# A change to a kernel

A Trainium2 kernel in raw Bass. Each change is traced through the code before it is run; then its result is given, and at the end why.

## The inputs

From the reference program:

~~~python
D_MODEL = 1024
BATCH = 1
SEQ = 512
DEPTH = 2
CHUNK = 64
N_META = 16
HEAD_DIM = 64
N_Q_HEADS = D_MODEL // HEAD_DIM
N_KV_HEADS = N_Q_HEADS // 4
GROUP = N_Q_HEADS // N_KV_HEADS
WINDOW = 128
WINDOW_CHUNKS = WINDOW // CHUNK
CONV_CH = D_MODEL
CONV_K = 31
D_FF = ((8 * D_MODEL // 3 + 127) // 128) * 128
Q_W = N_Q_HEADS * HEAD_DIM
KV_W = N_KV_HEADS * HEAD_DIM
P_IN = 2 * CONV_CH + Q_W + 2 * KV_W + 2 * D_MODEL
EPS = 1e-6
NEG = -1e30
kernel_name = "hybrid_conformer_swa_sink_meta"
_drawn_inputs = setup_inputs
def setup_inputs(seed: int = 0) -> dict:
    key = jax.random.key(seed)
    ks = jax.random.split(key, 24)
    nrm = lambda k, shape, s: jax.random.normal(k, shape, jnp.float32) * s
    gain = lambda k, shape: 1.0 + nrm(k, shape, 0.05)
    return {
        "x": nrm(ks[0], (BATCH, SEQ, D_MODEL), 1.0),
        "meta_tokens": nrm(ks[1], (N_META, D_MODEL), 1.0),
        "ffn1_norm": gain(ks[2], (DEPTH, D_MODEL)),
        "ffn1_w_in": nrm(ks[3], (DEPTH, D_MODEL, 2 * D_FF), D_MODEL ** -0.5),
        "ffn1_w_out": nrm(ks[4], (DEPTH, D_FF, D_MODEL), D_FF ** -0.5),
        "mix_norm": gain(ks[5], (DEPTH, D_MODEL)),
        "w_in": nrm(ks[6], (DEPTH, D_MODEL, P_IN), D_MODEL ** -0.5),
        "gate_bias": nrm(ks[7], (DEPTH, 2 * D_MODEL), 0.02),
        "conv_w": nrm(ks[8], (DEPTH, CONV_K, CONV_CH), CONV_K ** -0.5),
        "conv_b": nrm(ks[9], (DEPTH, CONV_CH), 0.02),
        "conv_ln_g": gain(ks[10], (DEPTH, CONV_CH)),
        "conv_ln_b": nrm(ks[11], (DEPTH, CONV_CH), 0.02),
        "conv_w_out": nrm(ks[12], (DEPTH, CONV_CH, D_MODEL), CONV_CH ** -0.5),
        "q_norm": gain(ks[13], (DEPTH, HEAD_DIM)),
        "k_norm": gain(ks[14], (DEPTH, HEAD_DIM)),
        "attn_sinks": nrm(ks[15], (DEPTH, N_Q_HEADS), 0.5),
        "attn_w_out": nrm(ks[16], (DEPTH, Q_W, D_MODEL), Q_W ** -0.5),
        "w_out": nrm(ks[17], (DEPTH, D_MODEL, D_MODEL), D_MODEL ** -0.5),
        "ffn2_norm": gain(ks[18], (DEPTH, D_MODEL)),
        "ffn2_w_in": nrm(ks[19], (DEPTH, D_MODEL, 2 * D_FF), D_MODEL ** -0.5),
        "ffn2_w_out": nrm(ks[20], (DEPTH, D_FF, D_MODEL), D_FF ** -0.5),
    }
def setup_inputs(seed=0):
    import zlib
    import numpy as np
    out = dict(_drawn_inputs(seed))
    spreads = {}
    factors = {'gate_bias': 8.0,
     'conv_b': 3.191,
     'conv_ln_b': 6.589,
     'q_norm': 8.0,
     'k_norm': 8.0,
     'attn_sinks': 8.0}
    for name, (base, spread) in spreads.items():
        noise = np.random.default_rng([zlib.crc32(name.encode()), seed]).standard_normal(out[name].shape)
        drawn = base * np.exp(spread * noise) if base else spread * noise
        out[name] = __import__('jax').numpy.asarray(drawn.astype(out[name].dtype))
    for name, factor in factors.items():
        out[name] = (out[name] * factor).astype(out[name].dtype)
    return out
~~~

## The kernel

This version passes the check below. Parts that the changes do not touch are left out, as marked.

~~~python
from contextlib import ExitStack
import concourse.bass as bass
from concourse import mybir
F32, F32R = mybir.dt.float32, mybir.dt.float32r
ACT = mybir.ActivationFunctionType
ALU = mybir.AluOpType
AX = mybir.AxisListType
P = 128
DEPTH, D, SEQ, META = 2, 1024, 512, 16
CHUNK, HD, CONV_K = 64, 64, 31
FF = 2816
NT = META + SEQ
NH = NT // 2
KD, KF = D // P, FF // P
KB = KF // 2
NQ, NKV = D // HD, D // HD // 4
GROUPS = NKV
NCH = SEQ // CHUNK
PAD = CHUNK - META
WIN = 2 * CHUNK
NEG = -1e30
EPS = 1e-6
O_B, O_Q = D, 2 * D
O_K = O_Q + NQ * HD
O_V = O_K + NKV * HD
O_GA = O_V + NKV * HD
O_GB = O_GA + D
R_FFN1, R_MIX, R_FFN2, R_CB, R_LG, R_LB, R_GA, R_GB, R_CW = range(9)
ROWS = R_CW + CONV_K
TB_GATE, TB_CONV = R_GA * DEPTH, R_CW * DEPTH
A, B, GA, GB = "a", "b", "ga", "gb"
FILL = [
    [(A, 0), (B, 0), (A, 1), (B, 1), (A, 2), (B, 2), (GA, 0), (GB, 0)],
    [(A, 3), (B, 3), (A, 4), (B, 4), (A, 5), (B, 5), (GA, 1), (GB, 1)],
    [(A, 6), (B, 6), (A, 7), (B, 7), (GA, 2), (GB, 2), (GA, 3), (GB, 3)],
    [(GA, 4), (GB, 4), (GA, 5), (GB, 5), (GA, 6), (GB, 6), (GA, 7), (GB, 7)],
]
CONSTS = 4
PAR, PAR_SINK = 16 * 10, 16 * 2
PRE = 2
GB_N = 11
TAPS = 7
U_SLOTS = 4
B_IN1, B_OUT1, B_MIX = 0, 2 * KF, 2 * KF + 2 * KD
B_ATT = B_MIX + GROUPS * GB_N
B_CONV, B_MO = B_ATT + KD, B_ATT + 2 * KD
B_IN2 = B_MO + KD
B_OUT2 = B_IN2 + 2 * KF
NBLK = B_OUT2 + 2 * KD
T_IN1, T_OUT1, T_MIX = 0, 2 * KF, 2 * KF + KD
T_ATT = T_MIX + GROUPS * GB_N
T_CONV, T_MO = T_ATT + KD, T_ATT + 2 * KD
T_IN2 = T_MO + KD
T_OUT2 = T_IN2 + 2 * KF
NOUT = T_OUT2 + KD
NPOS = 1 + NCH
SB = 3
NBAT = NPOS // SB
WK = WIN + META
NS = 2 * SB * WK
PW = max(NS, 3 * NT // 2)
MB = 2 * META
def tok0(pos):
    return 0 if pos == 0 else META + CHUNK * (pos - 1)
def npos(pos):
    return META if pos == 0 else CHUNK
def build(nc, x, meta_tokens, ffn1_norm, ffn1_w_in, ffn1_w_out, mix_norm, w_in, gate_bias, conv_w,
# ... lines 68 to 71 left out
    with ctx:
        def sb(name, shape, dt=F32, at=ctx):
            return at.enter_context(nc.sbuf_tensor(name, shape, dt))
        def sem(name):
            return ctx.enter_context(nc.semaphore(name))
# ... lines 77 to 82 left out
        ident, ones = sb("ident", [P, P]), sb("ones", [P, P])
# ... lines 84 to 108 left out
        ah, al = sb("ah", [P, KD, NT], F32R, mix), sb("al", [P, KD, NT], F32R, mix)
        cv = sb("cv", [P, KD, NT], at=mix)
# ... lines 111 to 124 left out
        done = ExitStack()
# ... lines 126 to 128 left out
        acc_m, sq_m = pflat[:, 0:NT], pflat[:, NT:3 * NT].rearrange("p (s n) -> p s n", s=2)
        qsq = pflat[:, 0:2 * NT].rearrange("p (n j) -> p n j", j=2)
        po = ctx.enter_context(nc.psum_tensor("po", [P, 4, 512], F32))
        pstat = ctx.enter_context(nc.psum_tensor("pstat", [P, 2, 512], F32))
        ptr = ctx.enter_context(nc.psum_tensor("ptr", [P, 512], F32))
        pov = ctx.enter_context(nc.psum_tensor("pov", [P, 512], F32))
# ... lines 135 to 137 left out
        def score_col(i, h):
            return (2 * i + h) // SB * 512 + (2 * i + h) % SB * WK
        def s_win(i):
            a, step = score_col(i, 0), score_col(i, 1) + META - score_col(i, 0)
            return sflat[:, a:a + 2 * step].rearrange("p (h n) -> p h n", h=2)[:, :, 0:WIN]
        def slot(s):
            return po[:, 2 * s:2 * s + 2, 0:NH]
        def two(ap):
            return ap.rearrange("p (h n) -> p h n", h=2)
        def two1(ap):
            return ap.rearrange("p k (h n) -> p (k h) n", h=2)
# ... lines 149 to 174 left out
        conv_step = sem("conv_step")
        den_step, lay0 = sem("den_step"), sem("lay0")
        ln_acc, ln_mu, ln_d, ln_sq, ln_var = (sem(f"ln_{n}") for n in ("acc", "mu", "d", "sq", "var"))
# ... lines 178 to 182 left out
        def blk(l, n):
            return l * NBLK + n
        def tile(l, n):
            return l * NOUT + n
        def norm(l, which):
            return l * 3 + which
        @block.sync
        def _(sp):
# ... lines 191 to 193 left out
            def load_block(l, n, s, halves):
                sp.wait_ge(lo_done, blk(l, n) + 1)
                for dst, src in halves:
                    sp.dma_start(dst, src).then_inc(raw_in[s], 16)
            def square(l, n, s, w, col, layer=None):
                src = rows(w)
                layer = l if layer is None else layer
                load_block(l, n, s, [
                    (raw[:, s, k:k + 4, :],
                     src[:, bass.ds(layer, 1), k:k + 4, bass.ds(col, P)].rearrange("p l k n -> p (l k) n"))
                    for k in (4, 0)])
            def ffn_pair(l, layer, n_in, w_i, t):
                square(l, n_in + 2 * t, 0, w_i, t * P, layer)
                square(l, n_in + 2 * t + 1, 1, w_i, t * P + FF, layer)
            def ffn_loads(l, n_in, n_out, w_i, w_o, start):
                with sp.Fori(start, KF) as t:
                    ffn_pair(l, l, n_in, w_i, t)
                src = rows(w_o)
                with sp.Fori(0, KD) as m:
                    for s in range(2):
                        load_block(l, n_out + 2 * m + s, s, [
                            (raw[:, s, a:b, :],
                             src[:, bass.ds(l, 1), s * KB + a:s * KB + b, bass.ds(m * P, P)]
                             .rearrange("p l k n -> p (l k) n"))
                            for a, b in ((0, 6), (6, KB))])
# ... lines 219 to 252 left out
        def _(pool):
            nc.gpsimd.memset(eps64[:, :], HD * EPS).then_inc(lo_done, 2)
            nc.gpsimd.memset(ident[:, :], 0.0).then_inc(const_done, 1)
            nc.gpsimd.memset(ones[:, :], 1.0).then_inc(const_done, 1)
            nc.gpsimd.memset(eps1[:, :], EPS).then_inc(const_done, 1)
            pool.wait_ge(const_done, 3)
            nc.gpsimd.affine_select(out=ident[:, :], in_=ident[:, :], compare_op=ALU.not_equal, fill=1.0,
                                    base=0, pattern=[[-1, P]], channel_multiplier=1).then_inc(const_done, 1)
            def lo(l, n, s, k):
                pool.wait_ge(hi_done, blk(l, n) + 1)
                nc.gpsimd.tensor_tensor(wl[:, s, 0:k, :], raw[:, s, 0:k, :],
                                        wh[:, s, 0:k, :].bitcast(F32), ALU.subtract).then_inc(lo_done, 1)
# ... lines 265 to 274 left out
        def _(act):
# ... lines 276 to 288 left out
            def hi(l, half, s, k):
                pair = l * (NBLK // 2) + half
                act.wait_ge(raw_in[s], pair * 32 + 32)
                act.wait_ge(blk_used, pair * 2 + s + 1)
                func(wh[:, s, 0:k, :], raw[:, s, 0:k, :], ACT.Copy).then_inc(hi_done, 1)
            def x_parts(l, which, m, s, gain):
                act.wait_ge(acc_done, norm(l, which) * (KD + 2) + m + 1)
                xm = resid[:, bass.ds(m, 1), :].rearrange("p k n -> p (k n)")
                func(xh[:, bass.ds(m, 1), :].rearrange("p k n -> p (k n)"), xm, ACT.Identity,
                     scale=gain).then_inc(x_hi, 1)
                func(sq_of(which)[:, s, :], xm, ACT.Square).then_inc(x_sq, 1)
            def sq_of(which):
                return sq_m if which == 2 else sq_f[:, :, :]
            def gain_of(row, m):
                if row is None:
                    return gnext[:, bass.ds(m, 1)]
                return lp[:, bass.ds(m, 1), row:row + 1].rearrange("p a b -> p (a b)")
            def std(l, which):
                act.wait_ge(stat_ready, norm(l, which) + 1)
                func(two(t0[:, :]), pstat[:, :, 0:NH], ACT.Sqrt, bias=eps1[:, :], scale=1.0 / D)\
                    .then_inc(std_ready, 1)
            def ffn_in(l, half, f, n_in, t_in, which, nxt):
                def step(t, first, last):
                    def hi_s(s):
                        hi(l, nxt[0] // 2 if last else half + t + 1, s, nxt[1] if last else KD)
                    if first:
                        std(l, which)
                    hi_s(0)
                    act.wait_ge(out_taken, tile(l, t_in) + 2 * t + 3)
                    func(t0[:, :], t0[:, :], ACT.Silu).then_inc(silu_done, 1)
                    hi_s(1)
                    act.wait_ge(out_taken, tile(l, t_in) + 2 * t + 4)
                    func(hh[:, bass.ds(t, 1), :].rearrange("p k n -> p (k n)"), t1[:, :], ACT.Copy)\
                        .then_inc(h_hi, 1)
# ... lines 323 to 325 left out
                step(KF - 1, False, True)
            def resid_out(l, half, t_out, which, row, nxt):
                lw, ww = (l, which) if which < 3 else (l + 1, 0)
                def step(i, last):
                    for j in range(2):
                        m = 2 * i + j
                        for s in range(2):
                            if last and j:
                                hi(l, nxt[0] // 2, s, nxt[1])
                            else:
                                hi(l, half + m + 1, s, KB)
                        x_out(m, j)
                def x_out(m, j):
                    act.wait_ge(out_taken, tile(l, t_out) + m + 3)
                    x_parts(lw, ww, m, j, gain_of(row, m))
# ... lines 341 to 348 left out
            def attn_exp(l, g, b, i):
                if i == 0:
                    act.wait_ge(m_ready, (l * GROUPS + g) * NBAT + b + 1)
                for h in range(2):
                    scale, bias = qrms[:, b * SB + i, h:h + 1], negm[:, i, h:h + 1]
                    at = (2 * i + h) * WK
                    func(pw[:, (b + 1) % 2, at:at + WK], sflat[:, score_col(i, h):score_col(i, h) + WK],
                         ACT.Exp, scale=scale, bias=bias, accum_out=psum[:, i, h:h + 1])
                if i == SB - 1:
                    func(sexp[:, :, :], sdif[:, :, :], ACT.Exp).then_inc(exp_done, 1)
            def take_pt(l, g, pos):
                n = (l * GROUPS + g) * NPOS + pos
                act.wait_ge(tr_ready, n + 1)
                act.wait_ge(pv_done, n + 1)
                if pos:
                    func(pt[:, :, :], ptr[:, 0:2 * P].rearrange("p (h n) -> p h n", h=2), ACT.Copy)
                func(ptm[:, :], ptr[0:MB, 2 * P:3 * P], ACT.Copy).then_inc(pt_ready, 1)
            def o_view(ap3, b):
                lo_, hi_ = tok0(b * SB), tok0(b * SB + SB - 1) + CHUNK
                return ap3[:, :, lo_:hi_], pov[:, 0:384].rearrange("p (j n) -> p j n", j=2)[:, :, 0:hi_ - lo_]
            def take_o(l, g, b):
                act.wait_ge(pv_done, (l * GROUPS + g) * NPOS + (b + 1) * SB + 1)
                dst, src = o_view(ah[:, 2 * g:2 * g + 2, :], b)
                func(dst, src, ACT.Copy).then_inc(o_hi, 1)
            def head_std(l, g):
                act.wait_ge(qk_stat, l * GROUPS + g + 1)
                func(qstd[:, :, :], qss, ACT.Sqrt, bias=eps64[:, :]).then_inc(qstd_ready, 1)
                func(two(t0[0:HD, :]), pstat[0:HD, :, 0:NH], ACT.Sqrt, bias=eps1[0:HD, :],
                     scale=1.0 / HD).then_inc(kstd_ready, 1)
                func(vw[:, :, :], ptr[:, :].rearrange("p (c d) -> p c d", d=HD), ACT.Copy)
                func(vm[0:META, 0:HD], pov[0:META, 64:64 + HD], ACT.Copy)
                func(vm[:, HD:P], pov[0:MB, 128:128 + HD], ACT.Copy).then_inc(v_ready, 1)
            def fill_tanh(l, g, i):
                kind, j = FILL[g][i - 3]
                if kind == A:
                    return
                act.wait_ge(out_taken, tile(l, T_MIX) + g * GB_N + i + 3)
                if kind == B:
                    func(t1[:, :], t1[:, :], ACT.Tanh, scale=0.5).then_inc(tanh_done, 1)
                else:
                    buf, row = (ga, R_GA) if kind == GA else (gb, R_GB)
                    func(buf[:, j, :], buf[:, j, :], ACT.Tanh, scale=0.5,
                         bias=lp[:, j, row:row + 1])
            def square_q(l, g, j):
                act.wait_ge(out_taken, tile(l, T_MIX) + g * GB_N + j + 3)
                func(qsq[:, :, j], qb[:, :, j], ACT.Square).then_inc(qsq_ready, 1)
            with act.Fori(0, DEPTH) as l:
# ... lines 396 to 402 left out
                    def h(i):
                        n = B_MIX + g * GB_N + i + 2
                        hi(l, n // 2, n % 2, KD)
# ... lines 406 to 455 left out
                g = GROUPS - 1
                for pos in (6, 7, 8):
                    take_pt(l, g, pos)
                take_o(l, g, 2)
                def block_hi(n):
                    hi(l, n // 2, n % 2, KD)
                for i in (2, 3, 4):
                    block_hi(B_ATT + i)
                for k in range(KD):
                    act.wait_ge(ln_d, l * KD + k + 1)
                    act.wait_ge(ln_acc, l * 2 * KD + KD + max(k - 1, 0))
                    func(sq_m[:, k % 2, :], cv[:, k, :], ACT.Square).then_inc(ln_sq, 1)
                block_hi(B_ATT + 5)
                block_hi(B_ATT + 6)
                act.wait_ge(ln_var, l + 1)
                func(two(t0[:, :]), pstat[:, :, 0:NH], ACT.Sqrt, bias=eps1[:, :], scale=1.0 / D)\
                    .then_inc(ln_std, 1)
                for k in range(KD):
                    act.wait_ge(ln_y, l * KD + k + 1)
                    func(cv[:, k, :], cv[:, k, :], ACT.Silu, scale=lp[:, k, R_LG:R_LG + 1],
                         bias=lp[:, k, R_LB:R_LB + 1]).then_inc(ln_silu, 1)
                    act.wait_ge(ln_silu, l * KD + k + 1)
                    func(xh[:, k, :], cv[:, k, :], ACT.Copy).then_inc(ln_hi, 1)
                    if k in (1, 4, 7):
                        block_hi(B_ATT + {1: 7, 4: 8, 7: 9}[k])
                for m in range(KD):
                    block_hi(B_CONV + 2 + m)
                    act.wait_ge(mg_sum, l * KD + m + 1)
                    func(mh[:, m, :], t1[:, :], ACT.Copy).then_inc(mg_hi, 1)
                _, x_out = resid_out(l, 0, T_MO, 2, R_FFN2, None)
                with act.Fori(0, KD // 2) as i:
# ... lines 487 to 495 left out
        def _(pe):
            mm, tr = nc.tensor.matmul, nc.tensor.transpose
            def products(l, n, s, out_slot, kt, mh_, ml_, first=True, last=True, before=None, mid=None,
                         k0=0, done=True):
                pe.wait_ge(lo_done, blk(l, n) + 3)
                for k in range(k0, kt):
                    if before:
                        before(k)
                    if mid and k == kt // 2:
                        mid()
                    for w, v, end in ((wh, mh_, False), (wh, ml_, False), (wl, mh_, True)):
                        for h in range(2):
                            ins = mm(po[:, 2 * out_slot + h, 0:NH], w[:, s, k, :],
                                     v[:, k, h * NH:(h + 1) * NH],
                                     start=first and k == 0 and w is wh and v is mh_,
                                     stop=last and k == kt - 1 and end, skip_group_check=True)
                if done:
                    ins.then_inc(blk_used, 1)
            def free(l, t):
                pe.wait_ge(out_taken, tile(l, t) + 1)
            def stat(l, which):
                acc = acc_m if which == 2 else acc_f[:, :]
                pe.wait_ge(acc_done, (norm(l, which) + 1) * (KD + 2))
                for h in range(2):
                    ins = mm(pstat[:, h, 0:NH], ones[:, :], acc[:, h * NH:(h + 1) * NH], start=True, stop=True)
                ins.then_inc(stat_ready, 1)
            def x_tile(l, which):
                return lambda k: pe.wait_ge(x_lo, norm(l, which) * KD + k + 1)
            def ffn_in(l, n_in, t_in, which):
                def step(t, first):
                    free(l, t_in + 2 * t)
                    products(l, n_in + 2 * t, 0, 0, KD, xh, xl, before=x_tile(l, which) if first else None,
                             mid=(lambda: stat(l, which)) if first else None)
                    free(l, t_in + 2 * t + 1)
                    products(l, n_in + 2 * t + 1, 1, 1, KD, xh, xl)
                step(0, True)
                with pe.Fori(1, KF) as t:
                    step(t, False)
            def ffn_out(l, f, n_out, t_out):
                def step(i, first):
                    for j in range(2):
                        free(l, t_out + 2 * i + j)
                        for s in range(2):
                            if first and j == 0:
                                pe.wait_ge(h_lo, (l * 2 + f) * KF + KB * (s + 1))
                            products(l, n_out + 4 * i + 2 * j + s, s, j, KB,
                                     hh[:, s * KB:(s + 1) * KB, :], hl[:, s * KB:(s + 1) * KB, :],
                                     first=s == 0, last=s == 1)
                step(0, True)
                with pe.Fori(1, KD // 2) as i:
                    step(i, False)
# ... lines 547 to 564 left out
            tr(ptr[:, 0:P], ident[:, :], ident[:, :]).then_inc(blk_used, 2)
            mm(ptr[:, 0:1], ident[:, :], ones[:, 0:1], start=True, stop=True).then_inc(pv_done, 1)
            def head_stats(l, g):
                pe.wait_ge(ksq_ready, l * GROUPS + g + 1)
# ... lines 569 to 581 left out
            def scores(l, g, b):
# ... lines 583 to 587 left out
                for i in range(SB):
# ... lines 589 to 604 left out
                    else:
                        ins = mm(sflat[:, score_col(i, 0) + WIN:score_col(i, 1) + META]
                                 .rearrange("p (h n) -> p h n", h=2), q, meta, start=True, stop=True)
                ins.then_inc(s_ready, 1)
            def turn(l, g, pos):
                n = (l * GROUPS + g) * NPOS + pos
                b, i = pos // SB, pos % SB
                pe.wait_ge(p_ready, (l * GROUPS + g) * NBAT + b + 1)
                pe.wait_ge(pt_ready, n + 1)
                if pos:
                    for h in range(2):
                        at = (2 * i + h) * WK + h * META
                        tr(ptr[:, h * P:(h + 1) * P], pw[:, (b + 1) % 2, at:at + WIN], ident[:, :])
                at = 2 * i * WK + WIN
                tr(ptr[0:MB, 2 * P:3 * P], pw[:, (b + 1) % 2, at:at + MB], ident[:, :])\
                    .then_inc(tr_ready, 1)
            def mix_values(l, g, pos):
# ... lines 622 to 633 left out
                mm(dst, vm[:, :], cut(ptm[:, :]), start=pos == 0, stop=True,
                   skip_group_check=True).then_inc(pv_done, 1)
            def mixer_in(l):
                for g in range(GROUPS):
                    T = lambda pos, gg=g: turn(l, gg, pos)
                    V = lambda pos, gg=g: mix_values(l, gg, pos)
                    S = lambda b, gg=g: scores(l, gg, b)
                    before = g - 1
                    def do(*steps):
                        return lambda: [f() for f in steps]
                    mids = {7: do(lambda: S(1)), 8: do(lambda: V(0), lambda: T(1)),
                            9: do(lambda: V(2), lambda: T(3)), 10: do(lambda: V(4), lambda: T(5))}
                    ends = {3: do(lambda: head_stats(l, g)), 5: do(lambda: S(0)), 7: do(lambda: T(0)),
                            8: do(lambda: V(1), lambda: T(2), lambda: S(2)),
                            9: do(lambda: V(3), lambda: T(4)), 10: do(lambda: V(5), lambda: T(6))}
                    if g:
                        mids[0] = do(lambda: V(6, before), lambda: T(7, before))
                        ends[0] = do(lambda: V(7, before), lambda: T(8, before))
                        mids[1] = do(lambda: V(8, before))
                    else:
                        mids[0] = do(lambda: stat(l, 1))
                    for i in range(GB_N):
                        n = g * GB_N + i
                        free(l, T_MIX + n)
                        products(l, B_MIX + n, n % 2, n % 2, KD, xh, xl, mid=mids.get(i),
                                 before=x_tile(l, 1) if n == 0 else None)
                        if i in ends:
                            ends[i]()
            def attn_out_start(l):
                g = GROUPS - 1
                V = lambda pos: mix_values(l, g, pos)
                T = lambda pos: turn(l, g, pos)
                for m in range(2):
                    free(l, T_ATT + m)
                    products(l, B_ATT + m, m, m, KD - 2, ah, al, last=False, done=False,
                             mid=(lambda: (V(6), T(7))) if m == 0 else (lambda: V(8)))
                    if m == 0:
                        V(7)
                        T(8)
                pe.wait_ge(o_lo, (l + 1) * GROUPS * NBAT + 1)
                for m in range(2):
                    products(l, B_ATT + m, m, m, KD, ah, al, first=False, k0=KD - 2)
            with pe.Fori(0, DEPTH) as l:
                ffn_in(l, B_IN1, T_IN1, 0)
                ffn_out(l, 0, B_OUT1, T_OUT1)
                mixer_in(l)
                attn_out_start(l)
                for m in range(2, KD):
                    free(l, T_ATT + m)
                    products(l, B_ATT + m, m % 2, m % 2, KD, ah, al)
                    if m == 2:
                        pe.wait_ge(ln_acc, l * 2 * KD + KD - 1)
                        for h in range(2):
                            ins = mm(pstat[:, h, 0:NH], ones[:, :], acc_m[:, h * NH:(h + 1) * NH],
                                     start=True, stop=True)
                        ins.then_inc(ln_mu, 1)
                    if m == 4:
                        pe.wait_ge(ln_acc, (l + 1) * 2 * KD)
                        for h in range(2):
                            ins = mm(pstat[:, h, 0:NH], ones[:, :], acc_m[:, h * NH:(h + 1) * NH],
                                     start=True, stop=True)
                        ins.then_inc(ln_var, 1)
                for m in range(KD):
                    free(l, T_CONV + m)
                    products(l, B_CONV + m, m % 2, m % 2, KD, xh, xl,
                             before=(lambda k: pe.wait_ge(ln_lo, l * KD + k + 1)) if m == 0 else None)
                for m in range(KD):
                    free(l, T_MO + m)
                    products(l, B_MO + m, m % 2, m % 2, KD, mh, ml,
                             before=(lambda k: pe.wait_ge(mg_lo, l * KD + k + 1)) if m == 0 else None)
                ffn_in(l, B_IN2, T_IN2, 2)
                ffn_out(l, 1, B_OUT2, T_OUT2)
            pe.wait_ge(out_taken, DEPTH * NOUT + 2)
            for i in range(4):
# ... lines 708 to 710 left out
                for k in range(KD):
                    ins = tr(po[:, 2 * s + k // 4, (k % 4) * P:(k % 4 + 1) * P],
                             resid[:, k, META + i * P:META + (i + 1) * P], ident[:, :])
                ins.then_inc(fin_tr, 1)
        @block.vector
        def _(dve):
            tt, ts, stt = nc.vector.tensor_tensor, nc.vector.tensor_scalar, nc.vector.scalar_tensor_tensor
            flat = lambda ap: ap.rearrange("p k n -> p (k n)")
            def at(ap, m):
                return flat(ap[:, bass.ds(m, 1), :])
# ... lines 721 to 737 left out
            def x_lo_part(l, which, m, s, gain):
                n = norm(l, which)
                sq, acc = (sq_m, acc_m) if which == 2 else (sq_f[:, :, :], acc_f[:, :])
                dve.wait_ge(x_hi, n * KD + m + 1)
                stt(at(xl, m), at(resid, m), gain, at(xh, m).bitcast(F32),
                    ALU.mult, ALU.subtract).then_inc(x_lo, 1)
                dve.wait_ge(x_sq, n * KD + m + 1)
                dve.wait_ge(acc_done, n * (KD + 2) + m + 2)
                tt(acc, acc, sq[:, s, :], ALU.add).then_inc(acc_done, 1)
            for k in range(KD):
                x_lo_part(0, 0, k, k % 2, prm[:, k, R_FFN1 * DEPTH:R_FFN1 * DEPTH + 1])
            nc.vector.memset(sdif[:, :, :], 0.0).then_inc(out_taken, 2)
            nc.vector.memset(smax[:, :, :], 0.0).then_inc(o_lo, 1)
            def ready(l, n):
                dve.wait_ge(blk_used, blk(l, n) + 3)
            def rms_of(l, which):
                dve.wait_ge(std_ready, norm(l, which) + 1)
                nc.vector.reciprocal(rms[:, :], t0[:, :]).then_inc(rms_ready, 1)
            def ffn_in(l, f, n_in, t_in, which):
                rms_of(l, which)
                def step(t):
                    n = (l * 2 + f) * KF + t
                    dve.wait_ge(rms_ready, norm(l, which) + 1)
                    ready(l, n_in + 2 * t)
                    tt(two(t0[:, :]), slot(0), two(rms[:, :]), ALU.mult).then_inc(out_taken, 1)
                    dve.wait_ge(silu_done, n + 1)
                    tt(t0[:, :], t0[:, :], rms[:, :], ALU.mult).then_inc(sr_done, 1)
                    ready(l, n_in + 2 * t + 1)
                    dve.wait_ge(sr_done, n + 1)
                    tt(two(t1[:, :]), slot(1), two(t0[:, :]), ALU.mult).then_inc(out_taken, 1)
                    dve.wait_ge(h_hi, n + 1)
                    tt(at(hl, t), t1[:, :], at(hh, t).bitcast(F32), ALU.subtract).then_inc(h_lo, 1)
                with dve.Fori(0, KF) as t:
                    step(t)
# ... lines 772 to 779 left out
                        stt(two(at(resid, m)), slot(s), 0.5, two(at(resid, m)), ALU.mult, ALU.add)\
                            .then_inc(out_taken, 1)
                        gain = gnext[:, bass.ds(m, 1)] if row is None else flat(
                            lp[:, bass.ds(m, 1), row:row + 1])
                        x_lo_part(lw, ww, m, s, gain)
            def taps(l, first, last):
                for n in range(first, last):
                    pair, r = divmod(n, 2 * CONV_K)
                    j, k = 2 * pair + r % 2, r // 2
                    u = ub[:, j % U_SLOTS, k:k + NT]
                    w = lp[:, j, R_CW + k:R_CW + k + 1]
                    if k == 0:
                        dve.wait_ge(u_ready, l * KD + j + 1)
                        ts(cv[:, j, :], u, w, lp[:, j, R_CB:R_CB + 1], ALU.mult, ALU.add).then_inc(conv_step, 1)
                    else:
                        dve.wait_ge(conv_step, l * KD * CONV_K + n - 1)
                        stt(cv[:, j, :], u, w, cv[:, j, :], ALU.mult, ALU.add).then_inc(conv_step, 1)
            def take(l, g, i):
                n = g * GB_N + i
                ready(l, B_MIX + n)
                if i < 2:
                    dst = qb[:, :, i]
                elif i == 2:
                    dst = kvp[:, PAD:]
                else:
                    kind, j = FILL[g][i - 3]
                    if kind == A:
                        if j >= U_SLOTS:
                            dve.wait_ge(conv_step, l * KD * CONV_K + ((j - U_SLOTS) // 2 + 1) * 2 * CONV_K)
                        stt(two(ub[:, j % U_SLOTS, CONV_K - 1:]), slot(n % 2), 0.5, two(rms[:, :]),
                            ALU.mult, ALU.mult).then_inc(out_taken, 1)
                        return
                    dst = t1[:, :] if kind == B else (ga if kind == GA else gb)[:, j, :]
                tt(two(dst), slot(n % 2), two(rms[:, :]), ALU.mult).then_inc(out_taken, 1)
            def glu(l, g, i):
                if i < 3 or FILL[g][i - 3][0] != B:
                    return
                j = FILL[g][i - 3][1]
                dve.wait_ge(tanh_done, l * KD + j + 1)
                u = ub[:, j % U_SLOTS, CONV_K - 1:]
                stt(u, t1[:, :], 1.0, u, ALU.add, ALU.mult).then_inc(u_ready, 1)
            def head_rms(l, g):
                n = l * GROUPS + g
                dve.wait_ge(qstd_ready, n + 1)
                nc.vector.reciprocal(qrms[:, :, :], qstd[:, :, :]).then_inc(qrms_ready, 1)
                dve.wait_ge(kstd_ready, n + 1)
                dve.wait_ge(qrms_ready, n + 1)
                ts(nqrms[:, :, :], qrms[:, :, :], -1.0, None, ALU.mult)
                nc.vector.reciprocal(t0[0:HD, :], t0[0:HD, :]).then_inc(krms_ready, 1)
                dve.wait_ge(krms_ready, n + 1)
                stt(kn[0:HD, 0, PAD:], kvp[0:HD, PAD:], lgkq[:, :], t0[0:HD, :], ALU.mult, ALU.mult)\
                    .then_inc(kn_ready, 1)
            MAX_STEPS, DEN_STEPS = 2, 2
            def row_max(l, g, b):
                n = (l * GROUPS + g) * NBAT + b
                dve.wait_ge(s_ready, n + 1)
                if b == 0:
                    nc.vector.memset(s_win(0), NEG)
                    nc.vector.memset(s_win(1)[:, :, 0:CHUNK], NEG).then_inc(mask_done, 1)
                    dve.wait_ge(mask_done, l * GROUPS + g + 1)
                nc.vector.tensor_reduce(smax[:, :, :].rearrange("p i h -> p (i h)")
                                        .rearrange("p (b r) -> p b r", b=2), scr, AX.X,
                                        ALU.max).then_inc(max_step, 1)
                dve.wait_ge(max_step, n * MAX_STEPS + 1)
                tt(negm[:, :, :], smax[:, :, :], nqrms[:, b * SB:(b + 1) * SB, :], ALU.mult)\
                    .then_inc(max_step, 1)
                dve.wait_ge(max_step, n * MAX_STEPS + 2)
                ns = lsink[:, g:g + 1, :].to_broadcast([P, SB, 2])
                tt(negm[:, :, :], negm[:, :, :], ns, ALU.min).then_inc(neg_step, 1)
                dve.wait_ge(neg_step, n + 1)
                tt(sdif[:, :, :], negm[:, :, :], ns, ALU.subtract).then_inc(m_ready, 1)
            def norm_p(l, g, b):
                n = (l * GROUPS + g) * NBAT + b
                dve.wait_ge(exp_done, n + 1)
                tt(rden[:, :, :], psum[:, :, :], sexp[:, :, :], ALU.add).then_inc(den_step, 1)
                dve.wait_ge(den_step, DEN_STEPS * n + 1)
                nc.vector.reciprocal(rden[:, :, :], rden[:, :, :]).then_inc(den_step, 1)
                dve.wait_ge(den_step, DEN_STEPS * n + 2)
                w = pw[:, (b + 1) % 2, 0:NS].rearrange("p (t k) -> p t k", k=WK)
                rd = rden[:, :, :].rearrange("p i (h o) -> p (i h) o", o=1)
                tt(w, w, rd.to_broadcast([P, 2 * SB, WK]), ALU.mult).then_inc(p_ready, 1)
            def o_lo_part(l, g, b):
                dve.wait_ge(o_hi, (l * GROUPS + g) * NBAT + b + 1)
                a, z = tok0(b * SB), tok0(b * SB + SB - 1) + CHUNK
                src = pov[:, 0:384].rearrange("p (j n) -> p j n", j=2)[:, :, 0:z - a]
                js = slice(2 * g, 2 * g + 2)
                tt(al[:, js, a:z], src, ah[:, js, a:z].bitcast(F32), ALU.subtract).then_inc(o_lo, 1)
            with dve.Fori(0, DEPTH) as l:
                dve.wait_ge(x_sq, norm(l, 0) * KD + KD)
# ... lines 869 to 881 left out
                ts(lsink[:, :, :], lsink[:, :, :], -1.0, None, ALU.mult)
                ts(lp[:, :, R_GA:R_GB + 1], lp[:, :, R_GA:R_GB + 1], 0.5, None, ALU.mult).then_inc(lay, 1)
                dve.wait_ge(lay, l + 1)
                ffn_in(l, 0, B_IN1, T_IN1, 0)
# ... lines 886 to 888 left out
                nc.vector.memset(kn[:, :, 0:PAD], 0.0)
                nc.vector.memset(kn[HD:P, 0, PAD:], 0.0)
                nc.vector.memset(kn[0:HD, 1, PAD:], 0.0)
                nc.vector.memset(vm[:, :], 0.0)
                rms_of(l, 1)
                dve.wait_ge(rms_ready, norm(l, 1) + 1)
                tap = 0
                for g in range(GROUPS):
                    for i in range(GB_N):
                        take(l, g, i)
                        if i == 1 and g:
                            o_lo_part(l, g - 1, 2)
                        if i == 3:
                            head_rms(l, g)
                        if i == 5:
                            row_max(l, g, 0)
                        if i == 8:
                            norm_p(l, g, 1)
                            row_max(l, g, 2)
                        if i == 9:
                            o_lo_part(l, g, 0)
                        if i == 10:
                            o_lo_part(l, g, 1)
                        if (g, i) > (0, 6):
                            n = min(tap + TAPS, KD * CONV_K)
                            taps(l, tap, n)
                            tap = n
                        glu(l, g, i)
                        if i == 6:
                            norm_p(l, g, 0)
                            row_max(l, g, 1)
                        if i == 9:
                            norm_p(l, g, 2)
                o_lo_part(l, GROUPS - 1, 2)
                def take_att(m):
                    ready(l, B_ATT + m)
                    stt(two(gb[:, m, :]), two(gb[:, m, :]), 1.0, slot(m % 2), ALU.add, ALU.mult)\
                        .then_inc(out_taken, 1)
                taps(l, tap, KD * CONV_K)
                dve.wait_ge(conv_step, (l + 1) * KD * CONV_K)
                n = l * 2 * KD
                tt(acc_m, cv[:, 0, :], cv[:, 1, :], ALU.add).then_inc(ln_acc, 1)
                for k in range(2, KD):
                    dve.wait_ge(ln_acc, n + k - 1)
                    tt(acc_m, acc_m, cv[:, k, :], ALU.add).then_inc(ln_acc, 1)
                take_att(0)
                take_att(1)
                take_att(2)
                dve.wait_ge(ln_mu, l + 1)
                nc.vector.memset(acc_m, 0.0).then_inc(ln_acc, 1)
                for k in range(KD + 1):
                    if k < KD:
                        stt(two(cv[:, k, :]), pstat[:, :, 0:NH], -1.0 / D, two(cv[:, k, :]), ALU.mult,
                            ALU.add).then_inc(ln_d, 1)
                    if k:
                        dve.wait_ge(ln_sq, l * KD + k)
                        dve.wait_ge(ln_acc, n + KD + k - 1)
                        tt(acc_m, acc_m, sq_m[:, (k - 1) % 2, :], ALU.add).then_inc(ln_acc, 1)
                take_att(3)
                take_att(4)
                dve.wait_ge(ln_std, l + 1)
                nc.vector.reciprocal(rms[:, :], t0[:, :]).then_inc(ln_r, 1)
                dve.wait_ge(ln_r, l + 1)
                take_att(5)
                for k in range(KD + 1):
                    if k < KD:
                        tt(cv[:, k, :], cv[:, k, :], rms[:, :], ALU.mult).then_inc(ln_y, 1)
                    if k:
                        dve.wait_ge(ln_hi, l * KD + k)
                        tt(xl[:, k - 1, :], cv[:, k - 1, :], xh[:, k - 1, :].bitcast(F32), ALU.subtract)\
                            .then_inc(ln_lo, 1)
                    if k == 4:
                        take_att(6)
                take_att(7)
                for m in range(KD):
                    ready(l, B_CONV + m)
                    if m:
                        dve.wait_ge(mg_lo, l * KD + m)
                    stt(two(t1[:, :]), two(ga[:, m, :]), 1.0, slot(m % 2), ALU.add, ALU.mult)\
                        .then_inc(out_taken, 1)
                    dve.wait_ge(out_taken, tile(l, T_CONV) + m + 3)
                    tt(t1[:, :], t1[:, :], gb[:, m, :], ALU.add).then_inc(mg_sum, 1)
                    dve.wait_ge(mg_hi, l * KD + m + 1)
                    tt(ml[:, m, :], t1[:, :], mh[:, m, :].bitcast(F32), ALU.subtract).then_inc(mg_lo, 1)
                resid_out(l, B_MO, 1, T_MO, 2, R_FFN2)
                ffn_in(l, 1, B_IN2, T_IN2, 2)
# ... lines 975 to 979 left out
_INS = ["x", "meta_tokens", "ffn1_norm", "ffn1_w_in", "ffn1_w_out", "mix_norm", "w_in", "gate_bias",
        "conv_w", "conv_b", "conv_ln_g", "conv_ln_b", "conv_w_out", "q_norm", "k_norm", "attn_sinks",
        "attn_w_out", "w_out", "ffn2_norm", "ffn2_w_in", "ffn2_w_out"]
def kernel(**inputs):
# ... lines 984 to 988 left out
    for name in _INS:
        a = np.ascontiguousarray(inputs[name])
        arrays[f"in_{name}"] = a
        args.append(nc.dram_tensor(f"in_{name}", a.shape, mybir.dt.from_np(a.dtype), kind="ExternalInput").ap())
    out = nc.dram_tensor("out_0", (1, SEQ, D), F32, kind="ExternalOutput").ap()
# ... lines 994 to 997 left out
~~~

## The check

Each version is built for the chip and then run in the instruction-level simulator with its race detector on. The run must end, and the outputs must be finite and agree with the reference within bounds. A version can fail by a data race, a semaphore race, a deadlock, NaN or inf, wrong values, a read of memory that it has not written, or a refusal by the build. The simulator fills memory that was never written with NaN and refuses most reads of bytes that still belong to an earlier tile.

## Change 1, to the kernel above

~~~diff
--- before.py
+++ after.py
@@ -30,17 +30,19 @@
 TB_GATE, TB_CONV = R_GA * DEPTH, R_CW * DEPTH
 A, B, GA, GB = "a", "b", "ga", "gb"
 FILL = [
-    [(A, 0), (B, 0), (A, 1), (B, 1), (A, 2), (B, 2), (GA, 0), (GB, 0)],
-    [(A, 3), (B, 3), (A, 4), (B, 4), (A, 5), (B, 5), (GA, 1), (GB, 1)],
-    [(A, 6), (B, 6), (A, 7), (B, 7), (GA, 2), (GB, 2), (GA, 3), (GB, 3)],
+    [(A, 0), (B, 0), (A, 1), (B, 1), (A, 2), (B, 2), (A, 3), (B, 3)],
+    [(GA, 0), (GB, 0), (GA, 1), (GB, 1), (A, 4), (B, 4), (A, 5), (B, 5)],
+    [(GA, 2), (GB, 2), (GA, 3), (GB, 3), (A, 6), (B, 6), (A, 7), (B, 7)],
     [(GA, 4), (GB, 4), (GA, 5), (GB, 5), (GA, 6), (GB, 6), (GA, 7), (GB, 7)],
 ]
 CONSTS = 4
 PAR, PAR_SINK = 16 * 10, 16 * 2
 PRE = 2
 GB_N = 11
-TAPS = 7
+TAPS = (7, 7, 7, 7, 7, 7, 5, 7, 5, 5, 8)
+LATE = 10
 U_SLOTS = 4
+LN_SUMS = 2 * KD - 1
 B_IN1, B_OUT1, B_MIX = 0, 2 * KF, 2 * KF + 2 * KD
 B_ATT = B_MIX + GROUPS * GB_N
 B_CONV, B_MO = B_ATT + KD, B_ATT + 2 * KD
@@ -53,6 +55,21 @@
 T_IN2 = T_MO + KD
 T_OUT2 = T_IN2 + 2 * KF
 NOUT = T_OUT2 + KD
+def tap_order():
+    order, active, left = [], [0], {j: 0 for j in range(KD)}
+    nxt = 1
+    while active:
+        for j in list(active):
+            order.append((j, left[j]))
+            left[j] += 1
+            if left[j] == CONV_K:
+                active.remove(j)
+        if nxt < KD and (len(order) >= TAPS[5] + TAPS[6] if nxt == 1 else len(active) < 2):
+            active.append(nxt)
+            nxt += 1
+    return order
+ORDER = tap_order()
+STEP_OF = {tap: n + 1 for n, tap in enumerate(ORDER)}
 NPOS = 1 + NCH
 SB = 3
 NBAT = NPOS // SB
@@ -459,25 +476,28 @@
                 take_o(l, g, 2)
                 def block_hi(n):
                     hi(l, n // 2, n % 2, KD)
-                for i in (2, 3, 4):
-                    block_hi(B_ATT + i)
+                block_hi(B_ATT + 2)
+                block_hi(B_ATT + 3)
                 for k in range(KD):
                     act.wait_ge(ln_d, l * KD + k + 1)
-                    act.wait_ge(ln_acc, l * 2 * KD + KD + max(k - 1, 0))
+                    act.wait_ge(ln_acc, l * LN_SUMS + KD - 1 + max(k - 1, 0))
                     func(sq_m[:, k % 2, :], cv[:, k, :], ACT.Square).then_inc(ln_sq, 1)
+                    if k == 4:
+                        block_hi(B_ATT + 4)
                 block_hi(B_ATT + 5)
-                block_hi(B_ATT + 6)
                 act.wait_ge(ln_var, l + 1)
                 func(two(t0[:, :]), pstat[:, :, 0:NH], ACT.Sqrt, bias=eps1[:, :], scale=1.0 / D)\
                     .then_inc(ln_std, 1)
+                block_hi(B_ATT + 6)
                 for k in range(KD):
                     act.wait_ge(ln_y, l * KD + k + 1)
                     func(cv[:, k, :], cv[:, k, :], ACT.Silu, scale=lp[:, k, R_LG:R_LG + 1],
                          bias=lp[:, k, R_LB:R_LB + 1]).then_inc(ln_silu, 1)
                     act.wait_ge(ln_silu, l * KD + k + 1)
                     func(xh[:, k, :], cv[:, k, :], ACT.Copy).then_inc(ln_hi, 1)
-                    if k in (1, 4, 7):
-                        block_hi(B_ATT + {1: 7, 4: 8, 7: 9}[k])
+                    if k in (2, 6):
+                        block_hi(B_ATT + (7 if k == 2 else 8))
+                block_hi(B_ATT + 9)
                 for m in range(KD):
                     block_hi(B_CONV + 2 + m)
                     act.wait_ge(mg_sum, l * KD + m + 1)
@@ -678,21 +698,17 @@
                 ffn_out(l, 0, B_OUT1, T_OUT1)
                 mixer_in(l)
                 attn_out_start(l)
+                def ln_sum(count, done):
+                    pe.wait_ge(ln_acc, l * LN_SUMS + count)
+                    for h in range(2):
+                        ins = mm(pstat[:, h, 0:NH], ones[:, :], acc_m[:, h * NH:(h + 1) * NH],
+                                 start=True, stop=True)
+                    ins.then_inc(done, 1)
+                ln_sum(KD - 1, ln_mu)
                 for m in range(2, KD):
                     free(l, T_ATT + m)
-                    products(l, B_ATT + m, m % 2, m % 2, KD, ah, al)
-                    if m == 2:
-                        pe.wait_ge(ln_acc, l * 2 * KD + KD - 1)
-                        for h in range(2):
-                            ins = mm(pstat[:, h, 0:NH], ones[:, :], acc_m[:, h * NH:(h + 1) * NH],
-                                     start=True, stop=True)
-                        ins.then_inc(ln_mu, 1)
-                    if m == 4:
-                        pe.wait_ge(ln_acc, (l + 1) * 2 * KD)
-                        for h in range(2):
-                            ins = mm(pstat[:, h, 0:NH], ones[:, :], acc_m[:, h * NH:(h + 1) * NH],
-                                     start=True, stop=True)
-                        ins.then_inc(ln_var, 1)
+                    products(l, B_ATT + m, m % 2, m % 2, KD, ah, al,
+                             mid=(lambda: ln_sum(LN_SUMS, ln_var)) if m == 4 else None)
                 for m in range(KD):
                     free(l, T_CONV + m)
                     products(l, B_CONV + m, m % 2, m % 2, KD, xh, xl,
@@ -783,16 +799,14 @@
                             lp[:, bass.ds(m, 1), row:row + 1])
                         x_lo_part(lw, ww, m, s, gain)
             def taps(l, first, last):
-                for n in range(first, last):
-                    pair, r = divmod(n, 2 * CONV_K)
-                    j, k = 2 * pair + r % 2, r // 2
+                for j, k in ORDER[first:last]:
                     u = ub[:, j % U_SLOTS, k:k + NT]
                     w = lp[:, j, R_CW + k:R_CW + k + 1]
                     if k == 0:
                         dve.wait_ge(u_ready, l * KD + j + 1)
                         ts(cv[:, j, :], u, w, lp[:, j, R_CB:R_CB + 1], ALU.mult, ALU.add).then_inc(conv_step, 1)
                     else:
-                        dve.wait_ge(conv_step, l * KD * CONV_K + n - 1)
+                        dve.wait_ge(conv_step, l * KD * CONV_K + STEP_OF[j, k - 1])
                         stt(cv[:, j, :], u, w, cv[:, j, :], ALU.mult, ALU.add).then_inc(conv_step, 1)
             def take(l, g, i):
                 n = g * GB_N + i
@@ -805,7 +819,7 @@
                     kind, j = FILL[g][i - 3]
                     if kind == A:
                         if j >= U_SLOTS:
-                            dve.wait_ge(conv_step, l * KD * CONV_K + ((j - U_SLOTS) // 2 + 1) * 2 * CONV_K)
+                            dve.wait_ge(conv_step, l * KD * CONV_K + STEP_OF[j - U_SLOTS, CONV_K - 1])
                         stt(two(ub[:, j % U_SLOTS, CONV_K - 1:]), slot(n % 2), 0.5, two(rms[:, :]),
                             ALU.mult, ALU.mult).then_inc(out_taken, 1)
                         return
@@ -813,11 +827,12 @@
                 tt(two(dst), slot(n % 2), two(rms[:, :]), ALU.mult).then_inc(out_taken, 1)
             def glu(l, g, i):
                 if i < 3 or FILL[g][i - 3][0] != B:
-                    return
+                    return 0
                 j = FILL[g][i - 3][1]
                 dve.wait_ge(tanh_done, l * KD + j + 1)
                 u = ub[:, j % U_SLOTS, CONV_K - 1:]
                 stt(u, t1[:, :], 1.0, u, ALU.add, ALU.mult).then_inc(u_ready, 1)
+                return 1
             def head_rms(l, g):
                 n = l * GROUPS + g
                 dve.wait_ge(qstd_ready, n + 1)
@@ -892,9 +907,11 @@
                 nc.vector.memset(vm[:, :], 0.0)
                 rms_of(l, 1)
                 dve.wait_ge(rms_ready, norm(l, 1) + 1)
-                tap = 0
+                tap, inputs = 0, 0
                 for g in range(GROUPS):
                     for i in range(GB_N):
+                        if i == 9:
+                            o_lo_part(l, g, 0)
                         take(l, g, i)
                         if i == 1 and g:
                             o_lo_part(l, g - 1, 2)
@@ -902,54 +919,61 @@
                             head_rms(l, g)
                         if i == 5:
                             row_max(l, g, 0)
+                        if i == 6:
+                            norm_p(l, g, 0)
                         if i == 8:
                             norm_p(l, g, 1)
                             row_max(l, g, 2)
-                        if i == 9:
-                            o_lo_part(l, g, 0)
                         if i == 10:
                             o_lo_part(l, g, 1)
-                        if (g, i) > (0, 6):
-                            n = min(tap + TAPS, KD * CONV_K)
-                            taps(l, tap, n)
-                            tap = n
-                        glu(l, g, i)
+                        n = tap
+                        while n < min(tap + TAPS[i], len(ORDER)) and ORDER[n][0] < inputs:
+                            n += 1
+                        taps(l, tap, n)
+                        tap = n
+                        inputs += glu(l, g, i)
                         if i == 6:
-                            norm_p(l, g, 0)
                             row_max(l, g, 1)
                         if i == 9:
                             norm_p(l, g, 2)
-                o_lo_part(l, GROUPS - 1, 2)
                 def take_att(m):
                     ready(l, B_ATT + m)
                     stt(two(gb[:, m, :]), two(gb[:, m, :]), 1.0, slot(m % 2), ALU.add, ALU.mult)\
                         .then_inc(out_taken, 1)
-                taps(l, tap, KD * CONV_K)
+                late = len(ORDER) - tap
+                taps(l, tap, tap + min(late, LATE))
+                if late > LATE:
+                    o_lo_part(l, GROUPS - 1, 2)
+                    taps(l, tap + LATE, len(ORDER))
                 dve.wait_ge(conv_step, (l + 1) * KD * CONV_K)
-                n = l * 2 * KD
-                tt(acc_m, cv[:, 0, :], cv[:, 1, :], ALU.add).then_inc(ln_acc, 1)
-                for k in range(2, KD):
-                    dve.wait_ge(ln_acc, n + k - 1)
-                    tt(acc_m, acc_m, cv[:, k, :], ALU.add).then_inc(ln_acc, 1)
+                n = l * LN_SUMS
+                for k in range(1, KD):
+                    if k > 1:
+                        dve.wait_ge(ln_acc, n + k - 1)
+                    tt(acc_m, cv[:, 0, :] if k == 1 else acc_m, cv[:, k, :], ALU.add).then_inc(ln_acc, 1)
+                    if k == max(1, min(LATE - late, KD - 1)) and late <= LATE:
+                        o_lo_part(l, GROUPS - 1, 2)
                 take_att(0)
                 take_att(1)
-                take_att(2)
                 dve.wait_ge(ln_mu, l + 1)
-                nc.vector.memset(acc_m, 0.0).then_inc(ln_acc, 1)
                 for k in range(KD + 1):
                     if k < KD:
                         stt(two(cv[:, k, :]), pstat[:, :, 0:NH], -1.0 / D, two(cv[:, k, :]), ALU.mult,
                             ALU.add).then_inc(ln_d, 1)
                     if k:
                         dve.wait_ge(ln_sq, l * KD + k)
-                        dve.wait_ge(ln_acc, n + KD + k - 1)
-                        tt(acc_m, acc_m, sq_m[:, (k - 1) % 2, :], ALU.add).then_inc(ln_acc, 1)
+                        if k == 1:
+                            nc.vector.tensor_copy(acc_m, sq_m[:, 0, :]).then_inc(ln_acc, 1)
+                        else:
+                            dve.wait_ge(ln_acc, n + KD - 1 + k - 1)
+                            tt(acc_m, acc_m, sq_m[:, (k - 1) % 2, :], ALU.add).then_inc(ln_acc, 1)
+                    if k == 4:
+                        take_att(2)
                 take_att(3)
-                take_att(4)
                 dve.wait_ge(ln_std, l + 1)
                 nc.vector.reciprocal(rms[:, :], t0[:, :]).then_inc(ln_r, 1)
                 dve.wait_ge(ln_r, l + 1)
-                take_att(5)
+                take_att(4)
                 for k in range(KD + 1):
                     if k < KD:
                         tt(cv[:, k, :], cv[:, k, :], rms[:, :], ALU.mult).then_inc(ln_y, 1)
@@ -957,8 +981,9 @@
                         dve.wait_ge(ln_hi, l * KD + k)
                         tt(xl[:, k - 1, :], cv[:, k - 1, :], xh[:, k - 1, :].bitcast(F32), ALU.subtract)\
                             .then_inc(ln_lo, 1)
-                    if k == 4:
-                        take_att(6)
+                    if k == 3:
+                        take_att(5)
+                take_att(6)
                 take_att(7)
                 for m in range(KD):
                     ready(l, B_CONV + m)
~~~

### Trace

1. The hunks, in order.
 - `FILL`: tiles 3 to 10 of groups 0 to 2 are reordered, so B tiles now fall at i=10 in groups 0 to 2.
 - `TAPS` becomes an 11-tuple; `LATE=10` and `LN_SUMS=15` are added.
 - `tap_order`, `ORDER` and `STEP_OF` replace the pairwise tap order.
 - ScalarE tail: `block_hi` calls move, and the `ln_acc` target changes.
 - TensorE tail: `ln_sum` for the mean goes before m=2, and for the variance into the middle of m=4 (`pstat`, `acc_m`).
 - `taps`, `take`, `glu`: `conv_step` targets come from `STEP_OF`, and `glu` returns a count.
 - VectorE group loop: `o_lo_part(l,g,0)` moves before `take(9)`, `norm_p(0)` before the taps, and taps are limited by `inputs`.
 - VectorE tail: `o_lo_part(l,3,2)` moves among the sums, the memset of `acc_m` becomes a `tensor_copy`, and `take_att` calls move.

2. Tap order by hand. Channel 0 alone fills n=0..11, since TAPS[5]+TAPS[6]=12. Then (0,12),(1,0) take n=12,13, and so on to (0,30) at n=48. Channel 2 joins at n=51 and (1,30) is n=72. (2,30) is n=110, (3,30) n=134, (4,30) n=172, (5,30) n=196, (6,30) n=234. Channel 7 then ends alone at n=247. That is 248 entries, which matches KD*CONV_K, so `(l + 1) * KD * CONV_K` is met exactly.

3. Can `take` of an A tile wait on taps that VectorE has not yet issued, hanging itself? `inputs` becomes 1 after g0 i=4. Tap totals are 7 at i=5, 12 at i=6 (inputs 2), 19, 24 (inputs 3), 29, and 37 at i=10 (inputs 4). Group 1 reaches 79 at i=5 and 84 at i=6. A4 at i=7 waits for `STEP_OF[0,30]`=49; 84 are issued. A5 at i=9 needs 73; 96 are issued. Group 1 ends at 109 with inputs 6. In group 2, i=6 gives 156; A6 at i=7 needs 111, and A7 at i=9 needs 135. The group ends at 181 with inputs 8. Group 3 gives 223, 228, 235, 240, 245, then 248. No self-wait.

4. Is the input limit ever violated? The furthest channel at n=79 is 3 (inputs 4), at n=137 it is 5 (inputs 6), and at n=175 it is 6 (inputs 7, after B6 at i=8 of group 2). `ORDER[n][0] < inputs` guards it anyway, and `u_ready` is incremented by an earlier `glu`.

5. Do adjacent taps of one channel, such as (0,3) then (0,4), read `cv` stale? `dve.wait_ge(conv_step, l * KD * CONV_K + STEP_OF[j, k - 1])` waits for exactly the producing increment. The Trainium skill's VectorE page says a same-engine read after write needs a semaphore; this is one.

6. Slot reuse: A4 overwrites `ub` slot 0 after (0,30) completes, and earlier taps of channel 0 precede that in the chain. Slot 3 is now first written at g0 i=9, not in group 1; its writer, `glu` and taps are all on VectorE with waits. `cv` is first written at g0 i=5 rather than i=7. `take(0..5)` has by then waited `blk_used` for mixer products, past all TensorE reads of the FFN data.

7. B tiles at i=10: `glu(l,g,10)` waits `tanh_done` before `take(l,g+1,0)`. Could ScalarE place that tanh behind `square_q(l,g+1,0)`? The caller sits in lines 406 to 455, left out. `take(10)` itself increments `out_taken` before the wait, so what `fill_tanh` needs is present. `t1` users are at least two tiles apart, and each `glu` waits `tanh_done` before it reads `t1`.

8. `o_lo_part(l,g,0)` before `take(9)`: it waits `o_hi`, which follows `take_o`, which waits for V(2). V(2) is in the middle of product 9. That product's `free` wants tile 7 taken, so TensorE does not need `take(9)`. A hang would need ScalarE to run `fill_tanh(9)` ahead of `take_o(0)` in group 3 (tile (GA,7)); that order is in the left-out lines. `norm_p(0)` moved over only taps and `glu`, whose `conv_step` and `u_ready` are waited for only by VectorE in the printed lines.

9. With tap=248 at the end, `late`=0. `taps` issues nothing and `late > LATE` is false. In the sum loop `max(1, min(10, 7))`=7, so `o_lo_part(l,3,2)` runs once, after k=7. Product order on TensorE waits `o_lo` before k0=6, so the count `(l + 1) * GROUPS * NBAT + 1` still arrives. `o_hi` needs V(8), which needs no sum.

10. Removed cover: `acc_m` used to be written after the `o_hi` wait; now it precedes it. `acc_m` is `pflat[:, 0:528]`. PW=864, so it lies in `pw` buffer 0, used by batch 1. Batch 2 uses `(2 + 1) % 2`=1, columns 864 on, which T(6) to T(8) may still be reading. Buffer 0's last reader is T(5), in `mids[10]` of group 3. VectorE's `ready(l, B_MIX + 43)` waits for that product's last matmul, and matmuls complete in program order (the Trainium skill, TensorE). Disjoint and ordered. `sq_m` (528 to 1584) does reach buffer 1, but ScalarE writes it after its own `take_pt(8)` and `take_o`.

11. `ln_acc` counts: sums give 7, then copy plus 7 adds give 8, total 15. `ln_sum(KD - 1)` waits l*15+7. ScalarE's Square k waits 7+max(k-1,0): for k=2 that is 8, the copy having read `sq_m[0]`; for k=7 it is 13, the add of square 5. The add at k=2 waits n+8, at k=8 n+14. With l=1, n=15 and the first wait is 16. All consistent.

12. The copy replaces the memset: it writes `acc_m` after `dve.wait_ge(ln_mu, l + 1)`, so TensorE has read the mean sum, and after `ln_sq` for square 0. SBUF fp32 to SBUF, legal. `pstat` is rewritten for the variance only after `ln_acc` 15, behind every `ln_d` read on VectorE. It is a separate tensor from `po`, so the open accumulation in `po` is not disturbed by its `start=True`.

13. Tail for a cycle. Blocks 2..9 each appear once, in order, on ScalarE. m=2 wants `take_att(0)`, m=3 `take_att(1)`, m=4 `take_att(2)`, which VectorE issues at k=4 after add 3. That waits only for m=2. Square 4 then `block_hi(4)` wait for m=2; Squares 5 to 7 wait for ln_d after `take_att(2)`. The middle of m=4 waits for count 15, which needs only those Squares. `block_hi(5)` waits for m=3, then Sqrt waits for `ln_var`. `block_hi(6)` waits for m=4, already free to finish.

14. Silu loop: `take_att(4)` precedes it; `take_att(5)` at k=3 waits for m=5, which has `take_att(3)` and block 5. `block_hi(7)` at k=2 waits for m=5, `block_hi(8)` at k=6 for m=6, which wants `take_att(4)`. `block_hi(9)` waits for m=7, which wants `take_att(5)` and block 7. The first conv product wants `take_att(6)`, after the loop. No cycle.

15. The printed lines show no fault. The riskiest new access is the early write of `acc_m` over `pw`, closed by `ready` on product 43. What remains open is ScalarE's left-out order around `take_o(0)` and the tanh of tile 10. The forecast is a pass.

Verdict before the run: it passes the check (chance of passing: 77 in 100).

### Result

The version passed the check.

## Why change 1 passed

A near version deadlocked:

~~~text
DeadlockException: Deadlock detected!
simulate(): machine quiescent with 8 timeline(s) still parked — deadlock:
  Core 0: DVE waits for an instruction of its own.
  The program has branches, so an instruction said to be still to come may never run.
  Core 0: DVE is stuck at I-10467 (TensorScalarPtr, kernel.py:809): conv_step (Sem149) is 119 and must be >= 124. DVE I-9783 (TensorScalarPtr, kernel.py:793) adds 1 on each pass of its loop, and DVE is stuck in that loop at I-10467; 247 more instructions would add to it.
[cut]
~~~

From that version to this one (the hunks that bear on the fault; 7 others are left out):

~~~diff
--- before.py
+++ after.py
@@ -31,7 +31,7 @@
 A, B, GA, GB = "a", "b", "ga", "gb"
 FILL = [
-    [(A, 0), (B, 0), (A, 1), (B, 1), (A, 2), (B, 2), (GA, 0), (GB, 0)],
-    [(A, 3), (B, 3), (A, 4), (B, 4), (A, 5), (B, 5), (GA, 1), (GB, 1)],
-    [(A, 6), (B, 6), (A, 7), (B, 7), (GA, 2), (GB, 2), (GA, 3), (GB, 3)],
+    [(A, 0), (B, 0), (A, 1), (B, 1), (A, 2), (B, 2), (A, 3), (B, 3)],
+    [(GA, 0), (GB, 0), (GA, 1), (GB, 1), (A, 4), (B, 4), (A, 5), (B, 5)],
+    [(GA, 2), (GB, 2), (GA, 3), (GB, 3), (A, 6), (B, 6), (A, 7), (B, 7)],
     [(GA, 4), (GB, 4), (GA, 5), (GB, 5), (GA, 6), (GB, 6), (GA, 7), (GB, 7)],
 ]
@@ -40,6 +40,8 @@
 PRE = 2
 GB_N = 11
-TAPS = (8, 8, 9, 9, 9, 5, 3, 9, 4, 4, 7)
+TAPS = (7, 7, 7, 7, 7, 7, 5, 7, 5, 5, 8)
+LATE = 10
 U_SLOTS = 4
+LN_SUMS = 2 * KD - 1
 B_IN1, B_OUT1, B_MIX = 0, 2 * KF, 2 * KF + 2 * KD
 B_ATT = B_MIX + GROUPS * GB_N
@@ -54,4 +56,19 @@
 T_OUT2 = T_IN2 + 2 * KF
 NOUT = T_OUT2 + KD
+def tap_order():
+    order, active, left = [], [0], {j: 0 for j in range(KD)}
+    nxt = 1
+    while active:
+        for j in list(active):
+            order.append((j, left[j]))
+            left[j] += 1
+            if left[j] == CONV_K:
+                active.remove(j)
+        if nxt < KD and (len(order) >= TAPS[5] + TAPS[6] if nxt == 1 else len(active) < 2):
+            active.append(nxt)
+            nxt += 1
+    return order
+ORDER = tap_order()
+STEP_OF = {tap: n + 1 for n, tap in enumerate(ORDER)}
 NPOS = 1 + NCH
 SB = 3
@@ -784,7 +800,5 @@
                         x_lo_part(lw, ww, m, s, gain)
             def taps(l, first, last):
-                for n in range(first, last):
-                    pair, r = divmod(n, 2 * CONV_K)
-                    j, k = 2 * pair + r % 2, r // 2
+                for j, k in ORDER[first:last]:
                     u = ub[:, j % U_SLOTS, k:k + NT]
                     w = lp[:, j, R_CW + k:R_CW + k + 1]
@@ -806,5 +820,5 @@
                     if kind == A:
                         if j >= U_SLOTS:
-                            dve.wait_ge(conv_step, l * KD * CONV_K + ((j - U_SLOTS) // 2 + 1) * 2 * CONV_K)
+                            dve.wait_ge(conv_step, l * KD * CONV_K + STEP_OF[j - U_SLOTS, CONV_K - 1])
                         stt(two(ub[:, j % U_SLOTS, CONV_K - 1:]), slot(n % 2), 0.5, two(rms[:, :]),
                             ALU.mult, ALU.mult).then_inc(out_taken, 1)
@@ -904,37 +920,41 @@
                         if i == 5:
                             row_max(l, g, 0)
+                        if i == 6:
+                            norm_p(l, g, 0)
                         if i == 8:
                             norm_p(l, g, 1)
                             row_max(l, g, 2)
-                        if i == 9:
-                            o_lo_part(l, g, 0)
                         if i == 10:
                             o_lo_part(l, g, 1)
-                        n = min(tap + TAPS[i], inputs // 2 * 2 * CONV_K)
+                        n = tap
+                        while n < min(tap + TAPS[i], len(ORDER)) and ORDER[n][0] < inputs:
+                            n += 1
                         taps(l, tap, n)
                         tap = n
                         inputs += glu(l, g, i)
                         if i == 6:
-                            norm_p(l, g, 0)
                             row_max(l, g, 1)
                         if i == 9:
                             norm_p(l, g, 2)
-                o_lo_part(l, GROUPS - 1, 2)
                 def take_att(m):
                     ready(l, B_ATT + m)
                     stt(two(gb[:, m, :]), two(gb[:, m, :]), 1.0, slot(m % 2), ALU.add, ALU.mult)\
                         .then_inc(out_taken, 1)
-                taps(l, tap, KD * CONV_K)
+                late = len(ORDER) - tap
+                taps(l, tap, tap + min(late, LATE))
+                if late > LATE:
+                    o_lo_part(l, GROUPS - 1, 2)
+                    taps(l, tap + LATE, len(ORDER))
                 dve.wait_ge(conv_step, (l + 1) * KD * CONV_K)
-                n = l * 2 * KD
-                tt(acc_m, cv[:, 0, :], cv[:, 1, :], ALU.add).then_inc(ln_acc, 1)
-                for k in range(2, KD):
-                    dve.wait_ge(ln_acc, n + k - 1)
-                    tt(acc_m, acc_m, cv[:, k, :], ALU.add).then_inc(ln_acc, 1)
+                n = l * LN_SUMS
+                for k in range(1, KD):
+                    if k > 1:
+                        dve.wait_ge(ln_acc, n + k - 1)
+                    tt(acc_m, cv[:, 0, :] if k == 1 else acc_m, cv[:, k, :], ALU.add).then_inc(ln_acc, 1)
+                    if k == max(1, min(LATE - late, KD - 1)) and late <= LATE:
+                        o_lo_part(l, GROUPS - 1, 2)
                 take_att(0)
                 take_att(1)
-                take_att(2)
                 dve.wait_ge(ln_mu, l + 1)
-                nc.vector.memset(acc_m, 0.0).then_inc(ln_acc, 1)
                 for k in range(KD + 1):
                     if k < KD:
~~~

The riskiest place is VectorE waiting on `conv_step`, a semaphore that in the printed lines only VectorE's own taps increment. `take` overwrites a `ub` slot for A4 to A7 and must first see the slot's earlier channel finished. A tap placed later in VectorE's program can never satisfy that wait.

The near version's message shows this: 119 against 124. With its `TAPS` and the cap `inputs // 2 * 2 * CONV_K`, the total is 24 after group 0. In group 1 it is 58 after i=3 and is cut from 67 to 62 at i=4, then ends at 94. Group 2 adds 8, 8 and 9, giving 119, and A6 at i=3 asks for `((6 - 4) // 2 + 1) * 62` = 124. The cap lost five taps, and five are missing.

Here `FILL` moves A6 to i=7, `ORDER` finishes channels 0 and 2 earlier (at 49 and 111 taps, not 61 and 123) and channels 1 and 3 later (at 73 and 135, not 62 and 124), the limit is `ORDER[n][0] < inputs`, and the wait is `STEP_OF[j - U_SLOTS, CONV_K - 1]`. Issued against needed: A4 84/49, A5 96/73, A6 156/111, A7 168/135. The kernel before the change had 126 against 124 at A6.

The rule comes from the code and the message: where only an in-order engine's own instructions raise a semaphore, it must already have issued the increments it waits for.

The trace in hindsight. The forecast was right, and step 3 decided it: its tap totals and the needs 49, 73, 111 and 135 recount correctly, as does step 2's order. Two side statements are false. Step 1, "tiles 3 to 10 of groups 0 to 2 are reordered": in group 0 only tiles 9 and 10 change. Step 13, "Square 4 then `block_hi(4)` wait for m=2": Square 4 waits for `ln_d` 5 and `ln_acc` 10 (layer 0); only `block_hi(4)` waits for m=2. Neither alters the conclusion. Steps 7 and 8 left ScalarE's unprinted order around the tile 10 tanh and `take_o(0)` open; the pass settles both for the simulator. Step 10's layout of `pflat` over `pw` rests on an unprinted definition. A chip was not run.

To carry over. When a change reorders work that an engine both counts and waits for, as with `TAPS`, `FILL` and `conv_step` here, total the increments issued before each wait, caps included, and compare them with the awaited value.
